# A change to a kernel

A Trainium2 kernel in Tile. Each change is traced through the code before it is run; then its result is given, and at the end why.

## The inputs

From the reference program:

~~~python
D_MODEL = 1024
BATCH = 1
SEQ = 256
DEPTH = 2
GRID_W = 64
CTX_LEN = 256
EPS = 1e-6
N_MOD = 6
ATTN_HEADS = 8
ATTN_KV_HEADS = 2
HEAD_DIM = 64
AXIS_DIM = HEAD_DIM // 2
ROPE_THETA = 10000.0
Q_BLOCK = 128
SSM_HEADS = 8
SSM_HEAD_DIM = 64
SSM_D_INNER = SSM_HEADS * SSM_HEAD_DIM
SSM_GROUPS = 2
SSM_STATE = 64
SSM_CONV_W = 3
SSM_CHUNK = 128
SSM_CONV_DIM = SSM_D_INNER + 2 * SSM_GROUPS * SSM_STATE
Q_DIM = ATTN_HEADS * HEAD_DIM
KV_DIM = ATTN_KV_HEADS * HEAD_DIM
IDX_K = Q_DIM
IDX_V = IDX_K + KV_DIM
IDX_Z = IDX_V + KV_DIM
IDX_XBC = IDX_Z + SSM_D_INNER
IDX_DT = IDX_XBC + SSM_CONV_DIM
IN_PROJ_DIM = IDX_DT + 2 * SSM_HEADS
MIX_OUT_DIM = Q_DIM + SSM_D_INNER
SC_CONV_W = 3
FFN_HIDDEN = -(-(8 * D_MODEL) // (3 * 256)) * 256
N_EVEN = (DEPTH + 1) // 2
N_ODD = DEPTH // 2
DEPTH_2 = 1
HG_HEADS = 4
HG_HEAD_DIM = 128
HG_WIDTH = HG_HEADS * HG_HEAD_DIM
DN_HEADS = 4
DN_HEAD_DIM = 128
DN_WIDTH = DN_HEADS * DN_HEAD_DIM
MIX_WIDTH = HG_WIDTH + DN_WIDTH
HG_CHUNK = 32
def setup_inputs(seed=0):
    out = dict(first_inputs(seed))
    for name, value in second_inputs(seed + 1).items():
        if name != "x":
            out[name + "_2"] = value
    return out
def setup_inputs(seed=0):
    import zlib
    import numpy as np
    out = dict(_drawn_inputs(seed))
    spreads = {}
    factors = {'ctx': 2.712,
     'hy_q_norm': 8.0,
     'hy_k_norm': 8.0,
     'hy_conv_b': 5.29,
     'hy_d_skip': 5.712,
     'hy_ssm_norm': 3.952,
     'ctx_2': 4.111,
     'c_ctx_2': 6.227,
     'norm1_w_2': 8.0,
     'norm2_w_2': 5.552,
     'hg_norm_w_2': 8.0,
     'dn_norm_w_2': 8.0,
     'b_group_2': 8.0,
     'b_expert_2': 53.019,
     'final_norm_w_2': 7.98}
    for name, (base, spread) in spreads.items():
        noise = np.random.default_rng([zlib.crc32(name.encode()), seed]).standard_normal(out[name].shape)
        drawn = base * np.exp(spread * noise) if base else spread * noise
        out[name] = jnp.asarray(drawn.astype(out[name].dtype))
    for name, factor in factors.items():
        out[name] = (out[name] * factor).astype(out[name].dtype)
    return out
~~~

## The kernel

This version passes the check below. Parts that the changes do not touch are left out, as marked.

~~~python
from contextlib import ExitStack
import numpy as np
import concourse.bass as bass
import concourse.tile as tile
from concourse import mybir
from concourse._compat import with_exitstack
F32 = mybir.dt.float32
F32R = mybir.dt.float32r
U32 = mybir.dt.uint32
I32 = mybir.dt.int32
AF = mybir.ActivationFunctionType
ALU = mybir.AluOpType
# ... lines 13 to 15 left out
P = 128
D = 1024
KT = D // P
# ... lines 19 to 41 left out
_SOFF, _SW = _offsets(_CST)
_SA = _SOFF["ui"][0]
# ... lines 44 to 52 left out
def _constants():
# ... lines 54 to 74 left out
    sel = np.zeros((P, 4, 32), np.float32)
# ... lines 76 to 85 left out
def _pack(inputs):
# ... lines 87 to 109 left out
    rows = {
# ... lines 111 to 121 left out
def tile_model(ctx: ExitStack, tc: tile.TileContext, aps: dict, out: bass.AP, dbg=None):
    nc = tc.nc
    stop = (dbg or {}).get("stop")
    cp = ctx.enter_context(tc.tile_pool(name="cp", bufs=1))
    ring = ctx.enter_context(tc.tile_pool(name="ring", bufs=1))
    sp = ctx.enter_context(tc.tile_pool(name="sp", bufs=2))
    dram = ctx.enter_context(tc.tile_pool(name="dram", bufs=1, space=DRAM))
    NRAW, NHL, NMW, NAHEAD = 3, 3, 12, 18
    states = ctx.enter_context(ExitStack())
    stp = states.enter_context(tc.tile_pool(name="states", bufs=1, side="right"))
    cols_sb = stp.tile([P, _CW], F32, name="cols_sb")
    rows_sb = stp.tile([P, _RW], F32, name="rows_sb")
    cst = (cp.tile([P, _SA], F32, name="cst"), stp.tile([P, _SW - _SA], F32, name="cst2"))
# ... lines 135 to 144 left out
    def cs(n):
        o, w = _SOFF[n]
        return cst[0][:, o:o + w] if o < _SA else cst[1][:, o - _SA:o - _SA + w]
    ident, ones = cs("ident"), cs("ones")
# ... lines 149 to 151 left out
    def banks(**tags):
        pst.close()
        psum["pool"] = pst.enter_context(tc.tile_pool(name="ps" + "".join(tags), bufs=1, space=PSUM))
        psum["tags"] = tags
    banks(A=5, F=2, G=1)
    def bank(name="b", tag=None):
        t = tag or tagsel[0]
        return psum["pool"].tile([P, 512], F32, tag=t, name=name, bufs=psum["tags"][t])
    side = []
    rate = [1]
    def pool(name):
        return tc.tile_pool(name=name, bufs=1, side="right" if tagsel[0] == "F" else "left")
    def pump(n=1):
        for _ in range(n):
# ... lines 166 to 181 left out
    def mm(o, l, r, start=True, stop=True):
        nc.tensor.matmul(o, l, r, start=start, stop=stop)
# ... lines 184 to 187 left out
    def f32(a):
        return a.bitcast(F32)
# ... lines 190 to 200 left out
        raw = ring.tile([P, 2048], F32, tag="raw", name="raw", bufs=NRAW)
# ... lines 202 to 204 left out
    def wsplit(raw, a, n):
        r = 1024 // n
        out = []
        for k0 in range(0, a, r):
            m = min(r, a - k0)
            hl = ring.tile([P, 2, 1024], F32R, tag="whl", name="whl", bufs=NHL)
# ... lines 211 to 222 left out
    def rsq(o, i, scale, eps, shape=None):
        nc.gpsimd.tensor_scalar(o, i, scale, eps, op0=ALU.mult, op1=ALU.add)
# ... lines 225 to 254 left out
            raw = ring.tile([P, 2048], F32, tag="raw", name="raw", bufs=NRAW)
# ... lines 256 to 320 left out
    def norm_steps(a, sh, hi, lo, src=None, xsplit=None):
# ... lines 322 to 328 left out
                    x = np_.tile([P, D], F32, tag="xn", name="xn", bufs=2)
# ... lines 330 to 351 left out
                    n = np_.tile([P, D], F32, tag="xn", name="xn", bufs=2)
# ... lines 353 to 355 left out
    X = [cp.tile([P, D], F32, name=f"x{b}") for b in range(2)]
# ... lines 357 to 364 left out
    def out_proj(w, lh, ll, gd, first=None):
        with tc.tile_pool(name="op", bufs=1) as op:
# ... lines 367 to 378 left out
        if dbg is not None and name in dbg:
            nc.gpsimd.dma_start(dbg[name], ap)
    def hybrid(begin):
        w = aps["hy_w_in"]
        with ExitStack() as stack:
# ... lines 384 to 388 left out
            with tc.tile_pool(name="nrm0", bufs=1) as np_:
                xT = np_.tile([P, KT, 512], F32, name="xT")
                for s in range(2):
                    xn = []
                    for b in range(2):
                        n = np_.tile([P, D], F32, tag="xn", name="xn", bufs=4)
# ... lines 395 to 416 left out
            hs = proj.enter_context(tc.tile_pool(name="hys", bufs=1))
# ... lines 418 to 422 left out
                t = hs.tile([P, 512], F32, tag="rp", name="cv", bufs=3)
# ... lines 424 to 466 left out
                t = hs.tile([P, 512], F32, tag="rp", name="rp", bufs=3)
# ... lines 468 to 482 left out
            for b in range(4):
# ... lines 484 to 486 left out
                sq = hs.tile([P, 512], F32, tag="rp", name="sq", bufs=3)[:, :P].rearrange("p (h d) -> p h d", h=2)
# ... lines 488 to 494 left out
                k2 = hs.tile([P, 2, 2, 64], F32, tag="k2", name="k2", bufs=2)
# ... lines 496 to 518 left out
                sq = hs.tile([P, 8, 64], F32, tag="rp", name="sq", bufs=3)
# ... lines 520 to 549 left out
            at = stack.enter_context(tc.tile_pool(name="at", bufs=1))
# ... lines 551 to 609 left out
                raw = ring.tile([P, 2048], F32, tag="raw", name="raw", bufs=NRAW)
# ... lines 611 to 617 left out
    def ssd(hp, xbc, dtT, gy):
# ... lines 619 to 693 left out
        for j in range(4):
            G = {}
            for dr in range(2):
# ... lines 697 to 711 left out
                last = (127, 128)[dr]
# ... lines 713 to 742 left out
        nc.scalar.activation(t, t, AF.Exp, scale=-1.0)
        nc.scalar.activation(t, t, AF.Ln, bias=1.0)
        nc.vector.scalar_tensor_tensor(o, x, 0.0, t, op0=ALU.max, op1=ALU.add)
    def ffn(i, a, sh):
        wg, wu, wd = aps["ffn_w_gate"][i], aps["ffn_w_up"][i], aps["ffn_w_down"][i]
        with tc.tile_pool(name=f"ff{i}", bufs=1) as fp:
# ... lines 749 to 751 left out
            with tc.tile_pool(name=f"fg{i}", bufs=1) as gp:
# ... lines 753 to 756 left out
                def down(c0, n, th, tl, last):
                    for nh in range(2):
                        o = [bank("do") for _ in range(2)]
                        wt = wtile(wsrc(wd, c0 // P, n // P, nh * 512, 512), n // P, 512)
                        for k in range(n // P):
                            for b in range(2):
                                mm3(o[b], (th[:, k, b * P:(b + 1) * P], tl[:, k, b * P:(b + 1) * P]),
                                    wt[k], k == 0, k == n // P - 1)
                        for b in range(2):
                            v = ac[b][:, nh * 512:(nh + 1) * 512]
                            x = X[b][:, nh * 512:(nh + 1) * 512]
                            if last:
                                residual(b, nh, o[b], g2, gp)
                            elif c0 == 0:
                                nc.scalar.copy(v, o[b])
                            else:
                                nc.vector.tensor_add(v, v, o[b])
                                if c0 == chunks[-2][0]:
                                    nc.vector.tensor_mul(v, v, g2[:, nh * 512:(nh + 1) * 512])
                                    nc.vector.tensor_add(x, x, v)
                for ci, (c0, n) in enumerate(chunks):
                    sl = []
                    for w in (wg, wu):
                        o = [bank("gu") for _ in range(2)]
# ... lines 781 to 788 left out
                        for b in range(2):
                            if w is wg:
                                t = gp.tile([P, 512], F32, tag=f"sl{b}", name="sl", bufs=1)
                                nc.scalar.activation(t[:, :n], o[b][:, :n], AF.Silu)
                                sl.append(t)
                            else:
                                nc.vector.tensor_mul(sl[b][:, :n], sl[b][:, :n], o[b][:, :n])
                    if prev is not None:
                        down(*prev, False)
                    th = gp.tile([P, 4, 256], F32R, tag="th", name="th", bufs=2)
                    tl = gp.tile([P, 4, 256], F32R, tag="tl", name="tl", bufs=2)
                    for b in range(2):
                        t = bank("tt")
                        for j in range(n // P):
                            nc.tensor.transpose(t[:, j * P:(j + 1) * P], sl[b][:, j * P:(j + 1) * P], ident)
# ... lines 804 to 806 left out
                down(*prev, True)
    def shortconv(a, sh, g1):
        w = aps["sc_w_in"]
        cw = col("scw").rearrange("p (f j) -> p f j", f=8)
        with tc.tile_pool(name="sc", bufs=1) as sc:
# ... lines 812 to 815 left out
            norm_mod(a, sh, hi, lo)
            for fg in range(4):
# ... lines 818 to 832 left out
                for f in range(2):
                    c = cw[:, fg * 2 + f, :]
                    nc.scalar.activation(y[:, f, :], p[:, f, :], AF.Copy, scale=c[:, 1:2])
                    nc.vector.scalar_tensor_tensor(y[:, f, 1:], p[:, f, :255], c[:, 0:1], y[:, f, 1:],
                                                   op0=ALU.mult, op1=ALU.add)
                    nc.vector.scalar_tensor_tensor(y[:, f, :255], p[:, f, 1:], c[:, 2:3], y[:, f, :255],
                                                   op0=ALU.mult, op1=ALU.add)
# ... lines 840 to 842 left out
            out_proj(aps["sc_w_out"], mh, ml, g1)
    def final(i, w=None):
        with tc.tile_pool(name=f"fn{i}", bufs=1) as fp:
            if w is None:
                w = fp.tile([P, D], F32, name="fnw")
                nc.gpsimd.dma_start(w, aps["fn"][i:i + 1, :].to_broadcast([P, D]))
            rs = rstd_x()
            for b in range(2):
                nc.vector.scalar_tensor_tensor(X[b], X[b], rs[:, b:b + 1], w, op0=ALU.mult, op1=ALU.mult)
                if i == 0:
                    for n in range(2):
                        jk = fp.tile([P, 512], F32, tag="jk", name="jk", bufs=2)
                        square_sum(SSQ[:, b, n:n + 1], X[b][:, n * 512:(n + 1) * 512], jk)
    def proj_tok(w, c0, hi, lo):
        o = [bank() for _ in range(2)]
# ... lines 858 to 865 left out
    def proj_T(w, c0, hi, lo):
        o = [bank() for _ in range(2)]
# ... lines 868 to 877 left out
    def log_forget(f, lf, kf):
        nc.scalar.activation(lf, f, AF.Abs)
        nc.scalar.activation(lf, lf, AF.Exp, scale=-1.0)
        nc.scalar.activation(lf, lf, AF.Ln, bias=1.0)
        nc.vector.scalar_tensor_tensor(kf, f, 0.0, lf, op0=ALU.max, op1=ALU.add)
        nc.vector.scalar_tensor_tensor(lf, f, 0.0, lf, op0=ALU.min, op1=ALU.subtract)
        nc.scalar.activation(kf, kf, AF.Exp, scale=-1.0)
    def flat(t):
        return t.rearrange("p a b -> p (a b)")
    def hg_ctx(hi, lo, S):
        w = aps["w_in_2"]
        with pool("hgc") as hp:
# ... lines 890 to 893 left out
            for dr in range(2):
# ... lines 895 to 900 left out
                for b in range(2):
                    o = bank()
                    cross = b == dr
                    mm(o, cs(("ls", "us")[dr]), lf[b], True, not cross)
# ... lines 905 to 917 left out
    def hg_tiles(hp):
        def big(n):
            return hp.tile([P, 4, 256], F32, name=n)
        A, U = [[big(f"{n}{d}") for d in range(2)] for n in "AU"]
        v = [hp.tile([P, 512], F32, name=f"hv{b}") for b in range(2)]
        g = [hp.tile([P, 4, P], F32, name=f"hg{b}") for b in range(2)]
        return A, U, big("hq"), v, g
    def hg_raw(hi, lo, raw, i):
        U, q = raw[1:3]
        po = yield from proj_T(aps["w_in_2"], (1536, 2048, 0)[i], hi, lo)
        for j, o in enumerate(po):
# ... lines 929 to 931 left out
            else:
                evict(U[i][:, hs, :], o)
    def hg_gates(raw, hp, bufs):
        A, U = raw[:2]
        for fn, kw in ((AF.Abs, {}), (AF.Exp, dict(scale=-1.0)), (AF.Ln, dict(bias=1.0))):
            for d in range(2):
                nc.scalar.activation(A[d], U[d] if fn == AF.Abs else A[d], fn, **kw)
            yield
        for d in range(2):
            for j in range(2):
                hs = slice(2 * j, 2 * j + 2)
                a, f = A[d][:, hs, :], U[d][:, hs, :]
                t = hp.tile([P, 2, 256], F32, tag="scr", name="t", bufs=bufs)
                nc.vector.scalar_tensor_tensor(t, f, 0.0, a, op0=ALU.min, op1=ALU.subtract)
# ... lines 946 to 948 left out
    def hg_rest(hi, lo, raw, i):
        v, g = raw[3:]
        o = yield from proj_tok(aps["w_in_2"], 512 + 512 * i, hi, lo)
        for b in range(2):
            if i == 0:
                nc.scalar.copy(v[b], o[b])
            else:
                nc.scalar.activation(flat(g[b]), o[b], AF.Silu)
                nc.gpsimd.tensor_mul(g[b], g[b], row("hgn").unsqueeze(1).to_broadcast([P, 4, P]))
    def hg_core(A, U, q, v, g, S, mh, ml, res):
        with tc.tile_pool(name="hgl", bufs=1) as hp:
# ... lines 960 to 962 left out
            ax = [U[c][:, :, :P] for c in range(2)]
# ... lines 964 to 972 left out
            kk, k2 = big("kk"), big("qq")
            nc.scalar.activation(kk, U[0], AF.Exp, scale=-1.0)
            nc.scalar.activation(k2, U[1], AF.Exp, scale=-1.0)
            nc.vector.tensor_add(kk, kk, k2)
            for c, o in enumerate(scores(kk, q)):
                nc.scalar.copy(at[c], o)
            for lv in range(8):
# ... lines 980 to 986 left out
                (afe, afl), (abe, abl) = halves(A[0]), halves(A[1])
                ufe, ubl = halves(U[0])[0], halves(U[1])[1]
                nc.scalar.activation(qe, abe, AF.Exp)
                nc.scalar.activation(ql, afl, AF.Exp)
                nc.scalar.activation(ke, ufe, AF.Exp, scale=-1.0)
                nc.scalar.activation(kl, ubl, AF.Exp, scale=-1.0)
                nc.vector.tensor_mul(qq, qq, q)
                for c, o in enumerate(scores(kk, qq, m == P)):
                    if m == P:
                        nc.scalar.copy(ax[c], o)
                    else:
                        msk = cs("xm")[:, lv * P:(lv + 1) * P].bitcast(U32).unsqueeze(1).to_broadcast([P, 4, P])
                        nc.vector.copy_predicated(at[c], msk, o)
                sh = list(abe.shape)
                if m < P:
                    nc.gpsimd.tensor_sub(ufe, ufe, afl[:, :, m - 1:m].to_broadcast(sh))
                    nc.gpsimd.tensor_sub(ubl, ubl, abe[:, :, 0:1].to_broadcast(sh))
                nc.gpsimd.tensor_add(afl, afl, afe[:, :, m - 1:m].to_broadcast(sh))
                nc.gpsimd.tensor_add(abe, abe, abl[:, :, 0:1].to_broadcast(sh))
                yield
            for dr in range(2):
                nc.scalar.activation(A[dr], A[dr], AF.Exp)
                nc.vector.tensor_mul(A[dr], A[dr], q)
            while "done" not in res:
                yield "idle"
            for c in range(2):
                o = bank("ho", "H")
                for h in range(4):
# ... lines 1015 to 1017 left out
                    for dr in range(2):
                        mm(o[:, e], A[dr][:, h, c * P:(c + 1) * P], S[:, dr, h, :], False, dr == 1)
                head_norm(o.rearrange("p (h e) -> p h e", h=4), g[c], None, big("kk")[:, :, :P], mh, ml, 0, c)
                yield
    def head_norm(o, g, pre, sq, mh, ml, k0, c):
# ... lines 1023 to 1031 left out
        for h in range(4):
            nc.scalar.activation(sq[:, h, :], o[:, h, :], AF.Copy, scale=ss[:, h:h + 1])
        nc.vector.tensor_mul(sq, sq, g)
        t = bank()
        for h in range(4):
            nc.tensor.transpose(t[:, h * P:(h + 1) * P], sq[:, h, :], ident)
        tv = t.rearrange("p (h t) -> p h t", h=4)
        split_to(mh[:, k0:k0 + 4, c * P:(c + 1) * P], ml[:, k0:k0 + 4, c * P:(c + 1) * P], tv)
    def dn_conv(i, hi, lo, lat, res, dp, hp, bufs):
        cw = col("dcw").rearrange("p (f j) -> p f j", f=12)
        po = yield from proj_T(aps["w_in_2"], 2560 + 512 * i, hi, lo)
        raw = []
# ... lines 1044 to 1046 left out
        def taps():
            r = dp.tile([P, 4, 256], F32, tag="q" if i == 0 else "big", name=f"qkv{i}", bufs=1 if i == 0 else 2)
            for j, o in enumerate(raw):
                for f in range(2):
                    y = r[:, 2 * j + f, :]
                    c = cw[:, 4 * i + 2 * j + f, :]
                    nc.scalar.activation(y, o[:, f, :], AF.Copy, scale=c[:, 4:5])
# ... lines 1054 to 1057 left out
                    for a in range(3):
                        for b in range(3):
# ... lines 1060 to 1065 left out
                            nc.vector.scalar_tensor_tensor(
                                yy, ov[:, r0 + dr:r1 + dr, c0 + dc:c1 + dc], c[:, 3 * a + b:3 * a + b + 1], yy,
                                op0=ALU.mult, op1=ALU.add)
# ... lines 1069 to 1087 left out
    def dn_core(res, S, lat, dp, both):
# ... lines 1089 to 1091 left out
        with pool("dn") as hp:
            abT = res["ab"]
            t = bank()
            for c in range(2):
                nc.tensor.transpose(t[:, c * 16:(c + 1) * 16], abT[:, c * P:(c + 1) * P], ident[:16, :16])
            tv = t[:, :32].rearrange("p (c n) -> p c n", c=2)
            x = hp.tile([P, 2, 16], F32, name="gx")
            nc.vector.tensor_scalar(x[:, :, :8], tv[:, :, :8], -1.0, None, op0=ALU.mult)
            nc.vector.tensor_add(x[:, :, 8:], tv[:, :, 8:], row("ddtb").unsqueeze(1).to_broadcast([P, 2, 8]))
            sx = hp.tile([P, 2, 16], F32, name="gsx")
            softplus(sx, x, hp, "gs")
            be = hp.tile([P, 2, 8], F32, name="be")
            nc.scalar.activation(be, sx[:, :, :8], AF.Exp, scale=-1.0)
# ... lines 1105 to 1107 left out
            nc.vector.scalar_tensor_tensor(la, sx[:, :, 8:], -1.0, na.unsqueeze(1).to_broadcast([P, 2, 8]),
                                           op0=ALU.mult, op1=ALU.mult)
# ... lines 1110 to 1112 left out
            mm(cv[:, 0, :, 0:4], cs("ui"), la[:, :, 0:4])
            mm(cv[:, 0, :, 4:8], cs("li"), la[:, :, 4:8])
            mm(cv[:, 1, :, 0:4], cs("ls"), la[:, :, 0:4])
            mm(cv[:, 1, :, 4:8], cs("us"), la[:, :, 4:8])
# ... lines 1117 to 1120 left out
            nc.vector.tensor_scalar(nbe, be, -1.0, None, op0=ALU.mult)
            def sc(name):
                return hp.tile([P, 4, P], F32, tag="s", name=name, bufs=3)
            def bc(v):
                return v.unsqueeze(2).to_broadcast([P, 4, P])
            Y, AT, WT, A, Q = {}, {}, {}, {}, {}
            def decays(gx, c, dr, eng):
                n = slice(dr * 4, dr * 4 + 4)
                lb = sc("lb")
                eng.tensor_mul(lb, cs(("ui", "li")[dr]).unsqueeze(1).to_broadcast([P, 4, P]), bc(la[:, c, n]))
                rb = bank("rb")
                mm(rb, cs(("ls", "us")[dr]), flat(lb))
                nc.scalar.activation(flat(gx), rb, AF.Exp)
            def begin(c):
                for dr in range(2):
                    A[c, dr] = hp.tile([P, 4, P], F32, tag="a", name="a", bufs=4 if both else 2)
                    decays(A[c, dr], c, dr, nc.gpsimd)
                    yield
            def setup(c):
# ... lines 1140 to 1143 left out
                for dr in range(2):
                    a = A[c, dr]
                    nc.vector.tensor_mul(flat(a), flat(a), kp)
                    for h in range(4):
                        n = dr * 4 + h
                        nc.vector.scalar_tensor_tensor(a[:, h, :], a[:, h, :], nbe[:, c, n:n + 1],
                                                       cs(("us", "ls")[dr]), op0=ALU.mult, op1=ALU.mult)
                    y = hp.tile([P, 4, P], F32, name=f"Y{c}{dr}")
                    Y[c, dr] = y
                    m0 = cs("xm")[:, 0:P].bitcast(U32).unsqueeze(1).to_broadcast([P, 4, P])
                    nc.scalar.copy(y, ident.unsqueeze(1).to_broadcast([P, 4, P]))
# ... lines 1155 to 1158 left out
            def attention(c):
# ... lines 1160 to 1163 left out
                for dr in range(2):
# ... lines 1165 to 1167 left out
                    nc.gpsimd.tensor_mul(gx, gx, cs(("ui", "li")[dr]).unsqueeze(1).to_broadcast([P, 4, P]))
# ... lines 1169 to 1171 left out
            def join(cs_, lv):
                m = 1 << lv
                gs = [(c, dr) for c in cs_ for dr in range(2)]
                for c in cs_:
                    T = {}
                    for g in gs:
# ... lines 1178 to 1182 left out
                        else:
                            t = bank()
                            for h in range(4):
                                nc.tensor.transpose(t[:, h * P:(h + 1) * P], Y[g][:, h, :], ident)
                            nc.scalar.copy(half(T[g], m, g[1]), half(t.rearrange("p (h t) -> p h t", h=4), m, g[1]))
                    yield
                    for g in T:
                        qp = bank("qp")
                        for h in range(4):
                            mm(qp[:, h * 64:(h + 1) * 64], A[g][:, h, :], half(T[g][:, h:h + 1, :], m, g[1]))
                        nc.scalar.copy(half(Q[g], m, g[1]), qp[:, :256].rearrange("p (h n m) -> p h n m", h=4, m=m))
                    yield
                for g in gs:
# ... lines 1196 to 1198 left out
                    msk = cs("xm")[:, lv * P:(lv + 1) * P].bitcast(U32).unsqueeze(1).to_broadcast([P, 4, P])
# ... lines 1200 to 1202 left out
            def weights(c):
                wt = dp.tile([P, 8, P], F32, tag="big", name="wT", bufs=2)
                WT[c] = wt
                for dr in (0, 1) if lat else (1 - c,):
# ... lines 1207 to 1211 left out
                    nc.scalar.activation(flat(wt[:, 4 * dr:4 * dr + 4, :]), t, AF.Copy, scale=-1.0)
# ... lines 1213 to 1219 left out
            for c in range(2):
                tk = slice(c * P, (c + 1) * P)
                t = bank()
                for h in range(4):
                    nc.tensor.transpose(t[:, h * P:(h + 1) * P], res["k"][:, h, tk], ident)
# ... lines 1225 to 1228 left out
                nc.vector.tensor_reduce(ss, sq, axis=AX.X, op=ALU.add)
# ... lines 1230 to 1234 left out
                for h in range(4):
                    nc.tensor.transpose(t[:, h * P:(h + 1) * P], KN[c][:, h, :], ident)
# ... lines 1237 to 1245 left out
            if lat:
# ... lines 1247 to 1256 left out
                nc.vector.tensor_scalar(rq, rq, P ** -0.5, None, op0=ALU.mult)
# ... lines 1258 to 1262 left out
            for c in range(2):
                t = bank()
                for h in range(4):
                    nc.tensor.transpose(t[:, h * P:(h + 1) * P], res["v"][:, h, c * P:(c + 1) * P], ident)
# ... lines 1267 to 1271 left out
            for step in range(2):
                for dr in range(2):
                    c = step if dr == 0 else 1 - step
                    tk = slice(c * P, (c + 1) * P)
                    zero = not lat and step == 0
# ... lines 1277 to 1282 left out
                    for h in range(4):
                        e = slice(h * P, (h + 1) * P)
                        mm(vp[:, e], Y[c, dr][:, h, :], V[c][:, h, :], True, zero)
                        if not zero:
# ... lines 1287 to 1290 left out
                    if lat:
# ... lines 1292 to 1297 left out
                        else:
                            for h in range(4):
                                nc.vector.scalar_tensor_tensor(O[c][:, h, :], qs[:, h * P:(h + 1) * P],
                                                               dec[:, 0, c, dr * 4 + h:dr * 4 + h + 1], O[c][:, h, :],
                                                               op0=ALU.mult, op1=ALU.add)
# ... lines 1303 to 1312 left out
                    if zero:
                        nc.scalar.copy(S[:, dr].rearrange("p h e -> p (h e)"), su)
                    else:
                        for h in range(4):
                            n = dr * 4 + h
                            nc.vector.scalar_tensor_tensor(S[:, dr, h, :], S[:, dr, h, :], dec[:, 2, c, n:n + 1],
                                                           su[:, h * P:(h + 1) * P], op0=ALU.mult, op1=ALU.add)
                    yield
            if lat:
                yield from wait("done")
                for c in range(2):
                    head_norm(O[c], res["zg"][c], rq[:, 4 * c:4 * c + 4], sc("hnq"), *res["done"], 4, c)
                    yield
    def mixer2_ctx(Shg, Sdn, a, sh):
        with pool("m2c") as dp:
            res = {}
            with pool("m2ch") as hp:
                hi = hp.tile([P, KT, 256], F32R, name="c_hi")
                lo = hp.tile([P, KT, 256], F32R, name="c_lo")
                yield from norm_steps(a, sh, hi, lo, src=aps["ctx_2"])
# ... lines 1333 to 1339 left out
    def mixer2(Shg, Sdn, a, sh):
        w = aps["w_in_2"]
        with tc.tile_pool(name="m2", bufs=1) as mp, ExitStack() as right:
            dp = right.enter_context(tc.tile_pool(name="m2d", bufs=1, side="right"))
            zg = [dp.tile([P, 4, P], F32, name=f"zg{b}") for b in range(2)]
            hi = mp.tile([P, KT, 256], F32R, name="l_hi")
            lo = mp.tile([P, KT, 256], F32R, name="l_lo")
            norm_mod(a, sh, hi, lo)
            res = {}
            with tc.tile_pool(name="hgr", bufs=1) as rp:
                hv = rp
                NS = 2
                raw = hg_tiles(rp)
# ... lines 1353 to 1374 left out
                for b, o in enumerate(po):
                    nc.scalar.activation(flat(zg[b]), o, AF.Silu)
                    nc.gpsimd.tensor_mul(zg[b], zg[b], row("dnn").unsqueeze(1).to_broadcast([P, 4, P]))
                res["zg"] = zg
                res["done"] = hi, lo
# ... lines 1380 to 1385 left out
                wload.extend(wloader(moes.enter_context(tc.tile_pool(name="mw", bufs=1, side="right"))))
                wload[1](NMW)
            out_proj(aps["w_out_2"], hi, lo, MOD["g1_2"])
    def route(lg, rp):
        def small(n, name):
            return rp.tile([P, 2, n], F32, name=name)
        def b4(v):
            return v.to_broadcast([P, 2, 4])
        iota4 = cs("iota")[:, :4].unsqueeze(1).to_broadcast([P, 2, 4])
        def first_max(v, name):
            m, oh, c, i = small(1, name + "m"), small(4, name + "o"), small(4, name + "c"), small(1, name + "i")
            nc.vector.tensor_reduce(m[:, :, 0], v, axis=AX.X, op=ALU.max)
            nc.vector.tensor_tensor(oh, v, b4(m), op=ALU.is_equal)
            nc.vector.scalar_tensor_tensor(c, oh, -1024.0, iota4, op0=ALU.mult, op1=ALU.add)
            nc.vector.tensor_reduce(i[:, :, 0], c, axis=AX.X, op=ALU.min)
            nc.vector.tensor_tensor(oh, c, b4(i), op=ALU.is_equal)
            return m, oh
        g = lg[:, :, 0:4]
        gm, G = first_max(g, "g")
        ex = small(4, "gex")
# ... lines 1406 to 1408 left out
        nc.vector.tensor_reduce(gw[:, :, 0], ex, axis=AX.X, op=ALU.add)
        nc.vector.reciprocal(gw, gw)
        e4 = small(4, "e4")
        tm = rp.tile([P, 2, 4, 4], F32, name="tm")
        for b in range(2):
            nc.vector.tensor_mul(tm[:, b], lg[:, b, 4:].rearrange("p (g j) -> p j g", g=4),
                                 G[:, b, :].unsqueeze(1).to_broadcast([P, 4, 4]))
        nc.vector.tensor_reduce(e4, tm, axis=AX.X, op=ALU.add)
        m1, O1 = first_max(e4, "a")
        e5 = small(4, "e5")
        nc.vector.scalar_tensor_tensor(e5, O1, -1e30, e4, op0=ALU.mult, op1=ALU.add)
# ... lines 1420 to 1432 left out
        sel, gate = small(16, "sel"), small(16, "gate")
        for b in range(2):
            gb = G[:, b, :].unsqueeze(2).to_broadcast([P, 4, 4])
            for o, i in ((sel, sj), (gate, gj)):
                nc.vector.tensor_mul(o[:, b, :].rearrange("p (g j) -> p g j", g=4), gb,
                                     i[:, b, :].unsqueeze(1).to_broadcast([P, 4, 4]))
        return sel, gate
    def router(a, sh):
        rw = col("rw").rearrange("p (k n) -> p k n", k=KT)
        wa = cp.tile([P, KT, 20], F32, name="wa")
        nc.vector.tensor_mul(wa, rw, a.unsqueeze(2).to_broadcast([P, KT, 20]))
        o = bank()
        for k in range(KT):
            mm(o[:, :20], sh[:, k:k + 1].to_broadcast([P, P]), rw[:, k, :], k == 0, k == KT - 1)
        cb = cp.tile([P, 20], F32, name="cb")
        nc.vector.tensor_add(cb, o[:, :20], row("bge"))
        return wa, cb
    def moe(a, sh, wa, cb):
        with tc.tile_pool(name="moe", bufs=1) as mp:
            xn = [mp.tile([P, D], F32, name=f"xn{b}") for b in range(2)]
            pos = mp.tile([P, 2, 16], F32, name="pos")
            gate = mp.tile([P, 2, 16], F32, name="gates")
# ... lines 1455 to 1463 stand in the diff
                            nc.tensor.transpose(t[:, (2 * j + b) * P:(2 * j + b + 1) * P],
                                                X[b][:, k * P:(k + 1) * P], ident)
                    (nc.scalar.copy if k2 == 0 else nc.vector.tensor_copy)(
                        xT[:, 2 * k2:2 * k2 + 2, :], t.rearrange("p (k t) -> p k t", k=2))
                for b in range(2):
                    for k in range(KT):
                        mm(o[:, b * 20:(b + 1) * 20], xT[:, k, b * P:(b + 1) * P], wa[:, k, :], k == 0, k == KT - 1)
                rs = rstd_x()
                lg = rp.tile([P, 2, 20], F32, name="lg")
                for b in range(2):
                    nc.vector.scalar_tensor_tensor(lg[:, b, :], o[:, b * 20:(b + 1) * 20], rs[:, b:b + 1], cb,
                                                   op0=ALU.mult, op1=ALU.add)
# ... lines 1476 to 1482 stand in the diff
                tot = rp.tile([P, 2, 16], F32, name="tot")
                nc.vector.tensor_copy(tot, o[:, 32:64].rearrange("p (b e) -> p b e", b=2))
                nc.vector.scalar_tensor_tensor(pos, o[:, :32].rearrange("p (b e) -> p b e", b=2), 1.0, sel,
                                               op0=ALU.add, op1=ALU.mult)
                cs1 = rp.tile([P, 16], F32, name="cs1")
                nc.vector.tensor_mul(cs1, tot[:, 0, :], sel[:, 1, :])
                nc.vector.tensor_add(pos[:, 1, :], pos[:, 1, :], cs1)
                nc.vector.tensor_scalar(pos, pos, -1.0, None, op0=ALU.add)
                nc.vector.tensor_copy(gate, gate_)
                nc.vector.tensor_add(tot[:, 0, :], tot[:, 0, :], tot[:, 1, :])
                ov = rp.tile([P, 3, 16], F32, name="ov")
                for i in range(3):
                    nc.vector.scalar_tensor_tensor(ov[:, i, :], tot[:, 0, :], 64.0 * (i + 1), cs("pow2"),
                                                   op0=ALU.is_gt, op1=ALU.mult)
# ... lines 1497 to 1503 stand in the diff
            return v.rearrange("a b -> (a b)").unsqueeze(0).to_broadcast([P, D]).unsqueeze(1)
        for e in range(16):
            srcs += [[wsrc(aps[w][e], k0, 2, 0, 512) for w in ("w_gate_2", "w_up_2")] for k0 in (0, 2, 4, 6)]
            srcs += [aps["w_down_2"][e][r * 256:(r + 1) * 256, :].rearrange("(a p) n -> p a n", p=P) for r in range(2)]
        srcs.append([wide(MOD["g2_2"]), wide(aps["fn"][1:2, :])])
        queue = []
        cnt = [0]
        def ahead(n):
            while len(queue) < n and cnt[0] < len(srcs):
                i = cnt[0] % (NMW + NRAW + NHL)
                if i < NMW:
                    t = wp.tile([P, 2048], F32, tag="mw", name="mw", bufs=NMW)
                elif i < NMW + NHL:
                    t = ring.tile([P, 2048], F32, tag="whl", name="mwl", bufs=NHL)
                else:
                    t = ring.tile([P, 2048], F32, tag="raw", name="mwr", bufs=NRAW)
                src = srcs[cnt[0]]
                if isinstance(src, list):
                    v = t.rearrange("p (i a n) -> p i a n", i=2, n=src[0].shape[-1])
                    for i in range(2):
                        nc.sync.dma_start(v[:, i], src[i])
                else:
                    v = t.rearrange("p (a n) -> p a n", a=src.shape[1])
                    nc.sync.dma_start(v, src)
                queue.append(v)
                cnt[0] += 1
        def take(n):
            ahead(n)
            out = queue[:n]
# ... lines 1533 to 1561 stand in the diff
            def affine(o, i, k):
                if k % 2:
                    nc.scalar.activation(o, i, AF.Identity, scale=a[:, k:k + 1], bias=sh[:, k:k + 1])
                else:
# ... lines 1566 to 1590 stand in the diff
                    for h in range(2):
                        last = nc.tensor.matmul(o[rows(h), :], x[:, k, :], w[k // 2][:, :, k % 2, h * 256:(h + 1) * 256],
                                                start=k == 0, stop=k == KT - 1)
                sl = mp.tile([P, 256], F32, tag="slx", name="sl", bufs=1)
# ... lines 1595 to 1602 stand in the diff
                nc.scalar.copy(aT, t[:, :256])
                o = bank("dn", "U")
                for k in range(4):
                    c0 = (k % 2) * P + (k // 2) * 64
                    for r in range(2):
# ... lines 1608 to 1617 stand in the diff
                    nc.vector.tensor_scalar(o1[:, b, :], iota, 64.0 * p, pos[:, b, e:e + 1], op0=ALU.add,
# ... lines 1619 to 1625 stand in the diff
                            mm(t[:, j * 64:(j + 1) * 64], xn[b][:, k * P:(k + 1) * P], o1[:, b, :], b == 0, b == 1)
# ... lines 1627 to 1690 stand in the diff
                    residual(b, nh, out_[b][nh], gw[:, 0, 0, :], mp)
            final(1, gw[:, 1, 0, :])
    def stopped(s):
        if stop != s:
            return False
        drain()
        for b in range(2):
            nc.sync.dma_start(out[b * P:(b + 1) * P, :], X[b])
        return True
    def gemvs():
        yield from mods(0, (1, 2))
# ... lines 1702 to 1729 left out
    drain()
    gvs.close()
    banks(A=4, F=2, H=2)
    final(0)
    if stopped("fn1"):
        return
    moes = ctx.enter_context(ExitStack())
    wload = []
    a2m = acol(MOD["sc2_2"], col("n22"), "a2m")
    rout = router(a2m, MOD["sh2_2"])
    c = MOD["c1_2"][0]
# ... lines 1741 to 1747 stand in the diff
def _build(nc, packed, dbg=None):
    args = {n: nc.dram_tensor(f"in_{n}_dram", a.shape, F32, kind="ExternalInput").ap() for n, a in packed.items()}
    o = nc.dram_tensor("out_0_dram", (256, D), F32, kind="ExternalOutput").ap()
    with tile.TileContext(nc, schedule_with_timeline_sim=True) as tc:
        tile_model(tc, args, o, dbg)
def kernel(**inputs):
    import concourse.bacc as _bacc
    from concourse.bass_utils import run_bass_kernel_spmd as _run
    packed = _pack(inputs)
    nc = _bacc.Bacc("TRN2", target_bir_lowering=False, num_devices=1)
    _build(nc, packed)
    r = _run(nc, [{f"in_{n}_dram": a for n, a in packed.items()}], core_ids=[0])
    return r.results[0]["out_0_dram"].reshape(1, 256, D)
~~~

## The check

Each version is built for the chip and then run in the instruction-level simulator with its race detector on. The run must end, and the outputs must be finite and agree with the reference within bounds. A version can fail by a data race, a semaphore race, a deadlock, NaN or inf, wrong values, a read of memory that it has not written, or a refusal by the build. The simulator fills memory that was never written with NaN and refuses most reads of bytes that still belong to an earlier tile. Tile gives a tile its slot at its first write; tiles of one tag take their slots in the order in which the code first writes them, while other ready work may be reordered; a deadlock over slots is found when the kernel is built.

## Change 1, to the kernel above

~~~diff
--- before.py
+++ after.py
@@ -1455,9 +1455,9 @@
             over = mp.tile([P, 3], I32, name="over")
             with tc.tile_pool(name="rt", bufs=1) as rp:
                 xT = rp.tile([P, KT, 256], F32, name="xT")
-                o = bank("lg")
+                o = bank("lg", "U")
                 for k2 in range(KT // 2):
-                    t = bank("xT", "F")
+                    t = bank("xT", "FG"[k2 % 2])
                     for j in range(2):
                         for b in range(2):
                             k = 2 * k2 + j
@@ -1476,7 +1476,7 @@
                 for b in range(2):
                     nc.scalar.activation(xn[b], X[b], AF.Copy, scale=rs[:, b:b + 1])
                 sel, gate_ = route(lg, rp)
-                o = bank("pos")
+                o = bank("pos", "U")
                 sf = sel.rearrange("p b e -> p (b e)")
                 mm(o[:, 0:32], cs("us"), sf)
                 mm(o[:, 32:64], ones, sf)
@@ -1497,7 +1497,13 @@
                 of = rp.tile([P, 3], F32, name="of")
                 nc.vector.tensor_reduce(of, ov, axis=AX.X, op=ALU.add)
                 nc.vector.tensor_copy(over, of)
-            experts(xn, pos, gate, over, a, sh)
+                z = rp.tile([P, 512], F32R, name="z")
+                nc.vector.tensor_scalar(z, X[0][:, :512], 0.0, 0.0, op0=ALU.mult, op1=ALU.min)
+                out_ = [[bank("cmb") for _ in range(2)] for _ in range(2)]
+                for b in range(2):
+                    for n in range(2):
+                        mm(out_[b][n], z[:, :P], z, True, False)
+            experts(xn, pos, gate, over, a, sh, out_)
     def wloader(wp):
         srcs = []
         def wide(v):
@@ -1533,29 +1539,25 @@
             del queue[:n]
             return out
         return take, ahead
-    def experts(xn, pos, gate, over, a, sh):
+    def experts(xn, pos, gate, over, a, sh, out_):
         take, ahead = wload
         with tc.tile_pool(name="ex", bufs=1) as mp:
-            out_ = [[bank("cmb") for _ in range(2)] for _ in range(2)]
             words = [nc.values_load(over[0:1, i:i + 1], min_val=0, max_val=65535) for i in range(3)]
             iota = cs("iota")
-            oh = mp.tile([P, 2, 16, 64], F32, name="oh")
-            for e0, e1 in ((0, 2), (2, 9), (9, 16)):
-                for b in range(2):
-                    nc.vector.tensor_tensor(oh[:, b, e0:e1], iota.unsqueeze(1).to_broadcast([P, e1 - e0, 64]),
-                                            pos[:, b, e0:e1].unsqueeze(2).to_broadcast([P, e1 - e0, 64]),
+            def onehot(q):
+                oh = mp.tile([P, 2, 2, 64], F32, tag="oh", name="oh", bufs=2)
+                for b in range(2):
+                    nc.vector.tensor_tensor(oh[:, b], iota.unsqueeze(1).to_broadcast([P, 2, 64]),
+                                            pos[:, b, 2 * q:2 * q + 2].unsqueeze(2).to_broadcast([P, 2, 64]),
                                             op=ALU.is_equal)
-            zero = cs("sel")[64:, :]
-            for b in range(2):
-                for n in range(2):
-                    mm(out_[b][n], zero, cst[0][64:, :512], True, False)
-            def gather(q, xg, k4):
-                t = bank("ga", "F")
+                return oh
+            def gather(oh, xg, k4):
+                t = bank("ga", "G")
                 for j in range(4):
                     k = 4 * k4 + j
                     for b in range(2):
                         mm(t[:, j * P:(j + 1) * P], xn[b][:, k * P:(k + 1) * P],
-                           oh[:, b, 2 * q:2 * q + 2, :].rearrange("p e s -> p (e s)"), b == 0, b == 1)
+                           oh[:, b].rearrange("p e s -> p (e s)"), b == 0, b == 1)
                 for j in range(4):
                     k = 4 * k4 + j
                     affine(xg[:, k, :], t[:, j * P:(j + 1) * P], k)
@@ -1566,25 +1568,16 @@
                     nc.vector.tensor_scalar(o, i, a[:, k:k + 1], sh[:, k:k + 1], op0=ALU.mult, op1=ALU.add)
             def rows(g):
                 return slice(64 * g, 64 * g + 64)
-            def places(q):
+            def places(oh):
                 t = bank("ohT", "F")
-                g = bank("gs", "F")
-                for b in range(2):
-                    nc.tensor.transpose(t[:, b * P:(b + 1) * P],
-                                        oh[:, b, 2 * q:2 * q + 2, :].rearrange("p e s -> p (e s)"), ident)
+                for b in range(2):
+                    nc.tensor.transpose(t[:, b * P:(b + 1) * P], oh[:, b].rearrange("p e s -> p (e s)"), ident)
                 for b in range(2):
                     for r in range(2):
-                        mm(t[rows(r), 256 + b * P:256 + (b + 1) * P], oh[:, b, 2 * q + 1 - r, :], ident)
-                for i in range(2):
-                    for r in range(2):
-                        for b in range(2):
-                            e = 2 * q + i
-                            mm(g[rows(r), i:i + 1], oh[:, b, e, :], gate[:, b, e:e + 1], b == 0, b == 1)
-                ohT = mp.tile([P, 2, 256], F32R, tag="ohT", name="ohT", bufs=2)
+                        mm(t[rows(r), 256 + b * P:256 + (b + 1) * P], oh[:, b, 1 - r, :], ident)
+                ohT = mp.tile([P, 2, 256], F32R, tag="ohT", name="ohT", bufs=1)
                 nc.scalar.copy(ohT.rearrange("p n t -> p (n t)"), t)
-                gs = mp.tile([P, 2], F32, tag="gs", name="gs", bufs=2)
-                nc.vector.tensor_copy(gs, g[:, :2])
-                return ohT, gs
+                return ohT
             def hidden(x, w):
                 o = bank("gu", "U")
                 for k in range(KT):
@@ -1595,8 +1588,13 @@
                 nc.scalar.activation(sl, o[:, :256], AF.Silu)
                 nc.vector.tensor_mul(sl, sl, o[:, 256:])
                 return sl, last
-            def down(sl, w, h):
+            def down(sl, w, h, oh, e, yh, yl):
                 t = bank("aT", "F")
+                for r in range(2):
+                    for b in range(2):
+                        mm(t[rows(r), 256:257], oh[:, b, :], gate[:, b, e:e + 1], b == 0, b == 1)
+                gs = mp.tile([P, 1], F32, tag="gs", name="gs", bufs=2)
+                nc.vector.tensor_copy(gs, t[:, 256:257])
                 for j in range(2):
                     nc.tensor.transpose(t[:, j * P:(j + 1) * P], sl[:, j * P:(j + 1) * P], ident)
                 aT = mp.tile([P, 256], F32, tag="aT", name="aT", bufs=1)
@@ -1608,10 +1606,13 @@
                         n = r ^ h
                         mm(o[rows(r), :], aT[:, c0:c0 + 64], w[4 + k // 2][:, k % 2, n * 512:(n + 1) * 512],
                            k == 0, k == 3)
-                return o
-            def gated(yh, yl, o, gs):
-                nc.scalar.activation(yh, o, AF.Copy, scale=gs)
-                nc.vector.scalar_tensor_tensor(yl, o, gs, f32(yh), op0=ALU.mult, op1=ALU.subtract)
+                for r in range(2):
+                    v = rows(r)
+                    nc.scalar.activation(yh[r ^ h][v, :], o[v, :], AF.Copy, scale=gs[v, :])
+                    nc.vector.scalar_tensor_tensor(yl[r ^ h][v, :], o[v, :], gs[v, :], f32(yh[r ^ h][v, :]),
+                                                   op0=ALU.mult, op1=ALU.subtract)
+            def outputs():
+                return [[mp.tile([P, 512], F32R, tag=f"y{u}{n}", name="y", bufs=2) for n in range(2)] for u in "hl"]
             def more(e, w, p):
                 o1 = mp.tile([P, 2, 64], F32, tag="o1", name="o1", bufs=1)
                 for b in range(2):
@@ -1619,7 +1620,7 @@
                                             op1=ALU.is_equal)
                 x = mp.tile([P, KT, 64], F32, tag="x1", name="x1", bufs=1)
                 for k4 in range(2):
-                    t = bank("g1", "F")
+                    t = bank("g1", "G")
                     for j in range(4):
                         k = 4 * k4 + j
                         for b in range(2):
@@ -1627,64 +1628,55 @@
                     for j in range(4):
                         k = 4 * k4 + j
                         affine(x[:, k, :], t[:, j * 64:(j + 1) * 64], k)
-                o = down(hidden(x, w)[0], w, 0)
+                y = outputs()
+                down(hidden(x, w)[0], w, 0, o1, e, *y)
                 t = bank("ohT", "F")
                 for b in range(2):
                     for r in range(2):
                         mm(t[rows(r), b * P:(b + 1) * P], o1[:, b, :], ident)
-                for r in range(2):
-                    for b in range(2):
-                        mm(t[rows(r), 256:257], o1[:, b, :], gate[:, b, e:e + 1], b == 0, b == 1)
                 ohT = mp.tile([P, 256], F32R, tag="ohTm", name="ohT", bufs=1)
                 nc.scalar.copy(ohT, t[:, :256])
-                gs = mp.tile([P, 1], F32, tag="gsm", name="gs", bufs=1)
-                nc.vector.tensor_copy(gs, t[:, 256:257])
-                yh = mp.tile([P, 512], F32R, tag="yhm", name="yh", bufs=1)
-                yl = mp.tile([P, 512], F32R, tag="ylm", name="yl", bufs=1)
-                gated(yh, yl, o, gs)
-                for b in range(2):
-                    for y in (yh, yl):
+                for b in range(2):
+                    for u in range(2):
                         for n in range(2):
-                            mm(out_[b][n], ohT[rows(n), b * P:(b + 1) * P], y[rows(n), :], False, False)
+                            mm(out_[b][n], ohT[rows(n), b * P:(b + 1) * P], y[u][n][rows(n), :], False, False)
             def combine(ohT, ys, last):
                 for b in range(2):
                     for n in range(2):
                         for u in range(2):
-                            mm(out_[b][n], ohT[:, n, b * P:(b + 1) * P], ys[n][u], False, last and u == 1)
+                            mm(out_[b][n], ohT[:, n, b * P:(b + 1) * P], ys[u][n], False, last and u == 1)
             def newx():
                 return mp.tile([P, KT, P], F32, tag="xg", name="xg", bufs=2)
+            oh = onehot(0)
             xg = newx()
             for k4 in range(2):
-                gather(0, xg, k4)
-            pl = places(0)
+                gather(oh, xg, k4)
+            done = None
             for e in range(16):
                 q, h = e // 2, e % 2
                 ahead(NAHEAD)
                 w = take(6)
+                if h == 0:
+                    ys = outputs()
+                    if q < 7:
+                        oh2, nxt = onehot(q + 1), newx()
                 sl, last = hidden(xg[:, :, rows(h)], w)
-                ohT, gs = pl
-                o = down(sl, w, h)
-                if h == 0:
-                    ys = [[mp.tile([P, 512], F32R, tag=f"y{n}{u}", name="y", bufs=1) for u in "hl"] for n in range(2)]
-                for r in range(2):
-                    gated(*[y[rows(r), :] for y in ys[r ^ h]], o[rows(r), :], gs[rows(r), h:h + 1])
+                down(sl, w, h, oh[:, :, h, :], e, *ys)
                 with tc.issue_after(last.ins):
+                    if h == 0 and q > 0:
+                        combine(*done, False)
                     if q < 7:
-                        if h == 0:
-                            nxt = newx()
-                        gather(q + 1, nxt, h)
-                        if h == 1:
-                            pl = places(q + 1)
-                    if h == 1 and q < 7:
-                        xg = nxt
-                        combine(ohT, ys, False)
+                        gather(oh2, nxt, h)
+                    if h == 1:
+                        done = places(oh), ys
+                        oh, xg = oh2, nxt
                 with tc.If((words[0] & (1 << e)) > 0):
                     more(e, w, 1)
                     with tc.If((words[1] & (1 << e)) > 0):
                         more(e, w, 2)
                         with tc.If((words[2] & (1 << e)) > 0):
                             more(e, w, 3)
-            combine(ohT, ys, True)
+            combine(*done, True)
             gw = take(1)[0]
             for nh in range(2):
                 for b in range(2):
@@ -1741,7 +1733,7 @@
     mixer2(*S, acol(c[:, 8:16], col("n12"), "a2l"), c[:, 0:8])
     if stopped("mx2"):
         return
-    banks(A=4, U=2, F=2)
+    banks(A=4, U=2, F=1, G=1)
     moe(a2m, MOD["sh2_2"], *rout)
     for b in range(2):
         nc.sync.dma_start(out[b * P:(b + 1) * P, :], X[b])
~~~

### Trace

**Step 1. Hunks in order.**
- H1: `lg` and `pos` move to tag U; the `xT` transposes alternate between F and G.
- H2: new `z` [P,512] F32R in pool `rt`; `out_` (four default-tag banks) is made and opened with `mm(..., z[:, :P], z, True, False)`; it is passed to `experts`.
- H3: `oh` for all 16 experts becomes `onehot(q)`, [P,2,2,64], tag `oh`, bufs 2; `gather` takes `oh` and uses G.
- H4: `places` loses the gate part; `ohT` goes from bufs 2 to 1.
- H5: `down` computes `gs` in column 256 of its F bank and does the gating; `outputs()` makes tags yh0, yh1, yl0, yl1, bufs 2.
- H6: `more` uses `outputs()` and `down`; its G bank is `g1`; the loop delays `combine` by one pair.
- H7: `banks(A=4, U=2, F=1, G=1)`, eight banks.

**Step 2. PSUM count and names.** 4+2+1+1 = 8 banks of 2 KiB, which is all a partition has. Every explicit tag after H7 is U, F or G, all declared. `tagsel` and the body of `rstd_x` are in left-out lines. The four `bank("cmb")` calls used the default tag before, so A with four slots covers them; `lg` and `pos` no longer take A first.

**Step 3. Router banks.** k2 = 0,1,2,3 uses F,G,F,G. Each bank gets four 128-column transposes and is emptied by the ScalarE or VectorE copy. `lg` holds one U slot until the two `lg[:, b, :]` reads, and `pos` the other. No circular wait exists.

**Step 4. Is `z` a legal and correct zero?** X times 0.0 is plus or minus zero for finite X, and `min` with 0.0 leaves a zero. The VectorE output is written as F32R, and both matmul operands are F32R: stationary [128,128], moving [128,512], output one full bank. With start true the whole bank and all four quadrants are written with 0. Later `combine` and `more` pass start false and add. The Trainium skill's PSUM page says a `first_mm` clears bits for its own bank only, and no other group opens in these four banks. `z` dies with `rt`, and the matmuls are accessors that its release depends on. The later residual writes to X come after the read.

**Step 5. Space.** In `ex`, `oh` goes from 8192 bytes to 2048, `ohT` from 4096 to 2048, and the y tiles from 8192+4096 to 16384. The net is -4096 bytes. `rt` grows by 2048 bytes, beside an 8 KiB `xT` and small tiles, while `ex` holds over 30 KiB at the same level after it. No overflow is indicated.

**Step 6. `oh` slots.** `onehot(0)` takes slot 0. At e=0 `onehot(1)` takes slot 1. At e=2 `onehot(2)` needs `oh(0)` gone: its readers are `gather` before the loop, `down` at e=0 and e=1, and `places(oh)` at e=1, all earlier. At e=14 no new one is made; at e=15 `places(oh)` is evaluated before `oh, xg = oh2, nxt`, so the stale rebinding harms nothing. The slices fit: `oh[:, b]` is [P,2,64], and `oh[:, :, h, :]` then `[:, b, :]` is [P,64].

**Step 7. Gate column in `down`.** Could the column be wiped? Order in bank t: for r=0, b=0 starts and b=1 adds; then r=1 likewise on quadrants 2 and 3. The VectorE copy to `gs` follows, then transposes into columns 0..255. Those transposes clear bits over the bank, but data stays, and the sum is finished. The copy and the transposes are on two engines in one bank, so Tile serializes them. Output rows 64r..64r+63 both get the gate of expert e's slots, matching the old `g[rows(r), i:i+1]`. In `more`, `o1` [P,2,64] has the same index form.

**Step 8. Half layout.** `o[rows(r)]` carries output half r^h. At h=0, `yh[0]` rows 0..63 and `yh[1]` rows 64..127 are written; at h=1, `yh[1]` rows 0..63 and `yh[0]` rows 64..127. `ohT[:,0]` has expert 2q on the low rows and 2q+1 on the high ones; `ohT[:,1]` comes from `oh[:, b, 1 - r, :]`, so it is swapped. Both agree, every row is written before `combine`, and `ys[u][n]` matches `outputs()`, whose outer index is u. In `more`, h=0 writes only `y[u][n][rows(n)]`, exactly what the matmul reads.
Operands: `gs[v, :]`, `o[v, :]` and `yh[..][v, :]` share a start partition; there is one PSUM input each.

**Step 9. y slots: can three sets be live at once?** At e=0, `ys(0)` is written; `more` writes a temporary set, read by its own matmuls inside the If. `more` with p=2 and p=3 reuses that slot. At e=1 `ys(0)` keeps its slot, and the temporary again uses the other. At e=2 `down` writes `ys(1)` into the slot the temporary left, then `combine` reads `ys(0)` under `issue_after`, before the If. So `more` at e=2 finds `ys(0)` released. The middle trip e=8 has `ys(4)` plus `ys(3)` until the combine, then `ys(4)` plus a temporary. At e=15 `ys(7)` plus a temporary. The maximum is two.
Would the third set need the oldest slot while `ys(0)` still holds it, as at the e=1 temporary? Only a fixed rotation would ask that; slots are taken from the free ones, and the temporary's slot is free.

**Step 10. `ohT` with one buffer.** `ohT(0)` is written at e=1 and read by `combine` at e=2. `ohT(1)` is written at e=3. At e=15 `places` writes `ohT(7)` after e=14's combine read `ohT(6)`; the final `combine(*done, True)` closes each accumulation. Pairs 0..6 are combined at e=2..14 and pair 7 at the end: eight, none lost.

**Step 11. Single F and G banks.** F order per trip: aT bank, then the `places` bank at h=1, then in the If the aT and `ohT` banks. An early gate matmul may hold F while `hidden` finishes, but `hidden` needs U, `xg` and weights, none of which waits on a later F tile. G is used by `gather` and `g1`, each emptied by `affine`. `issue_after(last.ins)` adds edges only from later PE work to an earlier matmul, so no cycle. `xg(q+2)` first writes at e=2q+2, after hidden(2q+1).

**Step 12. Weights.** `w` still serves `hidden`, `down` and `more` within its trip; `ahead` and `take` are unaltered.

**Step 13. Weighing.** Nothing found leads to a fault. The riskiest new access is `more` drawing from the y tags shared with the live `ys`; `combine(*done, False)` before the If, with bufs 2, closes it. The remaining doubt is the builder's slot choice across If blocks. A pass is forecast.

Verdict before the run: it passes the check (chance of passing: 80 in 100).

### Result

The version deadlocked.

~~~text
DeadlockException: Deadlock detected!
Tile mw_10548 (needed by I-10549, InstDMACopy from kernel.py::1530) is waiting for a slot of tag 'mw' (without tag= or offset=, a tile's tag is its name) of pool 'mw' (bufs=12); all of that tag's slots are held by mw_9736, mw_9739, mw_9742, mw_9745, mw_9748, mw_9750, mw_9752, mw_9755, mw_9758, mw_9761, mw_9764, mw_9766.
Tile mwr_11352 (needed by I-11353, InstDMACopy from kernel.py::1530) is waiting for a slot of tag 'raw' of pool 'ring' (bufs=3); all of that tag's slots are held by mwr_10164, mwr_10167, mwr_10169.
Tile mwl_11343 (needed by I-11344, InstDMACopy from kernel.py::1530) is waiting for a slot of tag 'whl' of pool 'ring' (bufs=3); all of that tag's slots are held by mwl_10155, mwl_10158, mwl_10161.
Tile oh_10962 (needed by I-10963, InstTensorTensor from kernel.py::1550) is waiting for a slot of tag 'oh' (without tag= or offset=, a tile's tag is its name) of pool 'ex' (bufs=2); all of that tag's slots are held by oh_10125, oh_10175.
Tile y_10277 (needed by I-10236, BassTileConditionalBlock from kernel.py::1673) is waiting for a slot of tag 'yh0' of pool 'ex' (bufs=2); only 1 of that tag's slots is held (by y_10171), but this control-flow block can't start until as many are free as its body uses.
If the tiles on a line above must be live at the same time, raise bufs= for their tag or give some of them another tag.
  line 1750, in kernel: _build(nc, packed)
  line 1743, in _build: with tile.TileContext(nc, schedule_with_timeline_sim=True) as tc:
~~~

## Trying a fix

The root line is the last: the If block cannot start because y_10277 needs tag `yh0` (bufs=2), of which only y_10171 holds a slot. `more` now calls `outputs()`, and the nested Ifs contain it three times, so the block evidently asks for both slots free at entry. But `ys` of pair 0, written at e=0, stays live until `combine(*done, False)` at e=2, after the blocks of e=0 and e=1. The waiting `mw`, `mwr`, `mwl` and `oh` tiles stand behind that block. `y = outputs()` in `more` set it off. The block needs y slots that no outside tile holds across it. With h=0 the two halves fill disjoint rows, so one high and one low tile under own tags suffice. The shared `gs` tag is freed before each If.

~~~diff
--- before.py
+++ after.py
@@ -1629,5 +1629,5 @@
                         k = 4 * k4 + j
                         affine(x[:, k, :], t[:, j * 64:(j + 1) * 64], k)
-                y = outputs()
+                y = [[mp.tile([P, 512], F32R, tag=f"y{u}m", name="y", bufs=1)] * 2 for u in "hl"]
                 down(hidden(x, w)[0], w, 0, o1, e, *y)
                 t = bank("ohT", "F")
~~~

The block's y tags are now used only inside it, so `ys` may stay live across it. Rows 0..63 hold half 0 and rows 64..127 half 1, as the matmuls read. The tiles add 4096 bytes, cancelling the change's saving of 4096: `ex` keeps its old size but for padding. Each nested trip reuses the slot after its matmuls. What remains is a fault hidden so far, chiefly over the single F and G banks or `gs` at block entry. Chance of passing: 82 in 100.

The patched version passed the check.

The run confirms that private y tags in `more` let the blocks start, and that the single F and G banks and the shared `gs` pass as they are; the patched version was not run on a chip. The patch cures the fault for the check. It gives up the sharing of `outputs()` by `more` and the 4096 bytes which that saved.

## Why change 1 failed

The message gives the rule: a control-flow block "can't start until as many are free as its body uses". One slot of the tag was free and the block still waited, so the body, nested blocks included, counted for both. A tile that lives across the block and that the body does not use therefore may not hold a slot that the body counts. Before the change the private tags `yhm` and `ylm`, with `bufs=1`, kept the block's tiles apart from the live `ys`.

On a chip. The build stops while the instructions are being ordered, so no program exists and nothing reaches a chip.

The trace in hindsight. Step 9 asked the wrong question. "`more` with p=2 and p=3 reuses that slot" and "The maximum is two" count tiles live at one moment, and as such a count the maximum stands. The false sentence is its closing answer, "Only a fixed rotation would ask that; slots are taken from the free ones, and the temporary's slot is free": one free slot did not let the block start. It did not ask what the outer `tc.If` must find free before it starts, though the printed code showed three `more` calls in one block.

Step 13 named the right access but closed it with `combine(*done, False)`, which is guarded by `if h == 0 and q > 0` and so cannot run before the blocks of e=0 and e=1. From e=2 on, the current pair's `ys` would still hold one of the two slots across the block. Step 11's "so no cycle" looked only at banks, `xg`, weights and `issue_after`, not at the block as a whole. The patched version kept those banks and passed. The byte sum in step 5 and the `oh` lifetimes in step 6 hold; neither touches this fault.

To carry over. When a tile made inside an `If` shares its tag with a tile live across that block, compare the slots of the tag that the whole body may use, nested blocks included and at most `bufs`, with the slots free before the block starts. If too few are free, write whatever frees the held slot before the block, raise `bufs=` for the tag until enough are free, or give the tiles separate tags.
